# A change to a kernel

A Trainium2 kernel in raw Bass for eight cores. Each change is traced through the code before it is run; then its result is given, and at the end why.

## The inputs

From the reference program:

~~~python
D_MODEL = 1024
BATCH = 8
SEQ = 2048
DEPTH = 4
DEC_BATCH = 128
DEC_SEQ = 8
PAST_LEN = 16384
N_MIXERS = 3
N_A = (DEPTH + 2) // 3
N_B = (DEPTH + 1) // 3
N_C = DEPTH // 3
CONV_W = 3
CHUNK = 128
B_HEADS = 4
B_HEAD_DIM = D_MODEL // B_HEADS
POOL_WINDOWS = (2, 4, 8, 16)
POOL_GROUPS = len(POOL_WINDOWS)
POOL_GROUP_DIM = D_MODEL // POOL_GROUPS
POOL_STATE = max(POOL_WINDOWS) - 1
D_FF = 2816
EPS = 1e-6
def setup_inputs(seed: int = 0) -> dict:
    key = jax.random.key(seed)
    ks = jax.random.split(key, 24)
    nrm = lambda k, shape, s: jax.random.normal(k, shape, jnp.float32) * s
    D = D_MODEL
    return {
        "x_prompt": nrm(ks[0], (BATCH, SEQ, D), 1.0),
        "x_sample": nrm(ks[1], (DEC_BATCH, DEC_SEQ, D), 1.0),
        "state_shortconv": nrm(ks[2], (N_A, DEC_BATCH, CONV_W - 1, D), 1.0),
        "state_pool": nrm(ks[3], (N_C, DEC_BATCH, POOL_STATE, D), 1.0),
        "state_ffnconv": nrm(ks[4], (DEPTH, DEC_BATCH, CONV_W - 1, D_FF), 1.0),
        "g_mix": 1.0 + nrm(ks[5], (DEPTH, D), 0.05),
        "g_ffn": 1.0 + nrm(ks[6], (DEPTH, D), 0.05),
        "g_final": 1.0 + nrm(ks[7], (D,), 0.05),
        "a_w_in": nrm(ks[8], (N_A, D, 3 * D), D ** -0.5),
        "a_conv": nrm(ks[9], (N_A, CONV_W, D), CONV_W ** -0.5),
        "a_w_out": nrm(ks[10], (N_A, D, D), D ** -0.5),
        "b_w_in": nrm(ks[11], (N_B, D, 2 * D), D ** -0.5),
        "b_g_v": 1.0 + nrm(ks[12], (N_B, D), 0.05),
        "b_w_s": nrm(ks[13], (N_B, B_HEADS, CHUNK, CHUNK), CHUNK ** -0.5),
        "b_bias": 1.0 + nrm(ks[14], (N_B, B_HEADS, CHUNK), 0.1),
        "b_w_out": nrm(ks[15], (N_B, D, D), D ** -0.5),
        "c_w_group": nrm(ks[16], (N_C, POOL_GROUPS, POOL_GROUP_DIM, POOL_GROUP_DIM), POOL_GROUP_DIM ** -0.5),
        "c_scale": 1.0 + nrm(ks[17], (N_C, D), 0.1),
        "f_w_up": nrm(ks[18], (DEPTH, D, 2 * D_FF), D ** -0.5),
        "f_conv": nrm(ks[19], (DEPTH, CONV_W, D_FF), CONV_W ** -0.5),
        "f_conv_b": nrm(ks[20], (DEPTH, D_FF), 0.02),
        "f_w_down": nrm(ks[21], (DEPTH, D_FF, D), D_FF ** -0.5),
    }
~~~

## The kernel

This version passes the check below. Parts that the changes do not touch are left out, as marked.

~~~python
from contextlib import ExitStack
import numpy as np
import concourse.bass as bass
import concourse.mybir as mybir
from concourse.bass_utils import run_bass_kernel_spmd
F32 = mybir.dt.float32
BF16 = mybir.dt.bfloat16
ALU = mybir.AluOpType
AF = mybir.ActivationFunctionType
D = 1024
KC = 8
DFF = 2816
MC = 22
DEPTH = 4
EPS = 1e-6
SEQ = 2048
NSEQ = 16
DSEQ = 8
TP = 1024
T0 = TP + NSEQ * DSEQ
NCORES = 8
WIN = (2, 4, 8, 16)
PV_GM = 0
PV_GF = 32
PV_GFIN = 64
PV_AC = 72
PV_CS = 120
PV_FC = 128
PV_FB = 392
PV_N = 480
def _kp(w, cols):
    k = w.shape[0] // 128
    return np.ascontiguousarray(w[:, cols].reshape(k, 128, -1).transpose(1, 0, 2))
LANES = ((0, 512), (512, 512), (1024, 128))
RING = 132
NLOADSEM = 16
def load_plan():
    plan = []
    for i in range(DEPTH):
        kind = i % 3
        if kind == 0:
            plan += [("ain", i, jc, 24) for jc in range(KC)]
            plan += [("out", i, q, 16) for q in range(4)]
        elif kind == 1:
            plan += [("bv", i, h, 32) for h in range(2)]
            plan += [("bu", i, q, 16) for q in range(4)]
            plan += [("out", i, q, 16) for q in range(4)]
        else:
            plan.append(("cg", i, 0, 16))
        plan += [("up", i, m, 16) for m in range(MC)]
        plan += [("dn", i, mo, 22) for mo in range(KC)]
    return plan
def pack_stream(inp):
    parts = []
    for kind, i, x, _ in load_plan():
# ... lines 56 to 73 left out
    return np.concatenate(parts, axis=1)
class Piece:
    __slots__ = ("kind", "key", "eng", "us", "info", "after", "left", "nexts", "rank", "takes", "gives",
                 "signals", "start", "end", "ready", "load", "order", "frees", "late")
    def __init__(self, kind, key, eng, us, rank, info):
        self.kind, self.key, self.eng, self.us, self.rank, self.info = kind, key, eng, us, rank, info
        self.after, self.nexts, self.late = [], [], []
        self.takes = self.gives = self.load = None
        self.signals = ()
        self.frees, self.order = False, None
        self.start = self.end = self.ready = 0.0
class Order:
    def __init__(self):
        self.pieces = []
        self.by = {}
        self.nth = {}
        self.loads = load_plan()
        self.first_load = {(k, i, x): j for j, (k, i, x, _) in enumerate(self.loads)}
    def add(self, kind, key, eng, us, after=(), rank=5, takes=None, gives=None, signals=(), load=None, late=(), **info):
        p = Piece(kind, key, eng, us, rank, info)
        p.takes, p.gives, p.signals, p.load = takes, gives, signals, load
        p.after = [a for a in after if a is not None]
        p.late = list(late)
        self.pieces.append(p)
        self.by[(kind,) + key] = p
        return p
    def lanes(self):
        mm = (0.2158, 0.2158, 0.0558)
        self.tail = [None, None, None]
        self.kept = {}
        for pi in range(2):
            for t in range(3 if pi == 0 else 2):
                self.lane(pi, t, mm[t])
    def pe(self, kind, key, us, t, **kw):
        p = self.add(kind, key, "pe", us, rank=(1, 3, 2)[t], t=t, **kw)
        if self.tail[t] is not None:
            p.after.append(self.tail[t])
        self.tail[t] = p
        return p
    def cost(self, t, wide, narrow):
        return wide if t < 2 else narrow
    def lane(self, pi, t, mm):
        sq = []
        for c in range(KC):
            ld = self.add("xin", (pi, c, t), "sp", self.cost(t, 0.8, 0.25),
                          after=[self.by.get(("yst", pi - 1, c, t))], rank=t, signals=(f"xin{c}_{t}",), pi=pi, c=c, t=t)
            sq.append(ld)
        self.squares(pi, "m0", t, sq)
        for i in range(DEPTH):
            kind = i % 3
            name = f"m{i}"
            if kind == 0:
                h = self.norm(pi, name, t, PV_GM + i * 8, "h")
                inner = self.conv(pi, i, t, "ain", KC, h, mm)
                res = self.outs(pi, i, t, "out", inner, mm, KC)
            elif kind == 1:
                h = self.norm(pi, name, t, PV_GM + i * 8, "h")
                inner = self.spatial(pi, i, t, h, mm)
                res = self.outs(pi, i, t, "out", inner, mm, KC)
            else:
                h = self.norm(pi, name, t, PV_GM + i * 8, "pool")
                res = self.groups(pi, i, t, h, mm)
            self.squares(pi, f"f{i}", t, res)
            h = self.norm(pi, f"f{i}", t, PV_GF + i * 8, "h")
            inner = self.conv(pi, i, t, "up", MC, h, mm)
            res = self.outs(pi, i, t, "dn", inner, mm, MC)
            self.squares(pi, f"m{i + 1}", t, res)
        self.norm(pi, f"m{DEPTH}", t, PV_GFIN, "y")
    def squares(self, pi, name, t, src):
        key = (pi, name, t)
        both = self.by.get(("res", pi, 2, "cg", 7, t)) if name == "f2" else None
        last = None
        for c in range(KC):
            s = self.add("sq", key + (c,), "act", self.cost(t, 0.55, 0.23), after=[src[c]], rank=1 if c == 7 else 4,
                         takes="sq" if 0 < c < 7 else None, signals=("sq",), c=c, t=t, name=name, pi=pi,
                         src=src[c].kind, skey=src[c].key)
            if c == 0:
                last = s
            elif c < 7:
                last = self.add("acc", key + (c,), "dve", self.cost(t, 0.75, 0.35), after=[last, s, both if c == 6 else None],
                                rank=3 if c == 6 else 4, gives=s, signals=("acc",), c=c, t=t, pi=pi, name=name)
        self.add("stat", key, "pe", self.cost(t, 0.43, 0.12), after=[last, s], rank=0, takes="st",
                 signals=("grp",), t=t)
    def norm(self, pi, name, t, goff, where):
        key = (pi, name, t)
        rs = self.add("rsq", key, "act", self.cost(t, 3.9, 3.2), after=[self.by[("stat",) + key]], rank=0,
                      gives=self.by[("stat",) + key], signals=("ln", "rs"), t=t)
        out = []
        before = None
        for c in range(KC):
            if where == "pool":
                hin = self.add("phin", (pi, t, c), "act", 0.2, after=[self.by.get(("phout",) + self.before_lane(pi, t) + (c,))],
                               rank=2, takes="hf", signals=("phin",), pi=pi, t=t, c=c)
                g = c // 2
                us = self.cost(t, 2.9 if g else 2.3, 1.0 + 0.35 * (g + 1))
                p = self.add("pool", (pi, t, c), "dve", us, after=[rs, hin, before], rank=4, signals=("nrm",),
                             key3=key, pi=pi, t=t, c=c, goff=goff)
                self.add("phout", (pi, t, c), "act", 0.2, after=[p], rank=2, gives=hin, signals=("phout",), pi=pi, t=t, c=c)
            else:
                p = self.add("nrm", key + (c,), "dve", self.cost(t, 0.75, 0.35), after=[rs, before],
                             rank=4, signals=("nrm",), where=where, c=c, t=t, goff=goff, pi=pi)
                if where == "y":
                    self.add("yst", (pi, c, t), "sp", 2.0, after=[p], rank=t, signals=(f"yst{c}_{t}",), pi=pi, c=c, t=t)
            before = p
            out.append(p)
        return out
    def before_lane(self, pi, t):
        if t == 2:
            return (None, 2)
        return (pi, 0) if t == 1 else (pi - 1, 1)
    def conv(self, pi, i, t, kind, count, h, mm):
        inner = []
        for m in range(count):
# ... lines 187 to 257 left out
    def outs(self, pi, i, t, kind, inner, mm, nk):
        res = []
        cuts = ((0, 8),) if nk == KC else ((0, 8), (8, 15), (15, 22))
        for mo in range(KC):
# ... lines 262 to 269 left out
                    first = g
                g.info["first"] = first
            g.frees = kind == "dn" or mo % 2 == 1
            res.append(self.add("res", key, "dve", self.cost(t, 0.7, 0.3), after=[g], rank=1 if mo == 7 else 3, gives=first,
                                signals=("res",), t=t, mo=mo, scale=None, grp=first, last=g))
        return res
    def groups(self, pi, i, t, d, mm):
        res = []
        for c in range(KC):
            key = (pi, i, "cg", c, t)
            g = self.pe("cg", key, 2 * mm, after=[d[c | 1]], takes="O", signals=("grp",),
                        load=(pi, self.first_load["cg", i, 0]), t=t, c=c, pi=pi)
            g.frees = c == 7
            res.append(self.add("res", key, "dve", self.cost(t, 0.75, 0.35), after=[g], rank=1 if c == 7 else 3, gives=g,
                                signals=("res",), t=t, mo=c, scale=PV_CS + c, grp=g, last=g))
        return res
    def arrange(self):
        pools = {"E": [0, 1], "L": [2, 3, 4], "O": [5, 6], "st": [7], "gt": [0, 1, 2], "sq": [0, 1], "hf": [0, 1]}
# ... lines 288 to 290 left out
        self.nloads = 2 * npass
# ... lines 292 to 299 left out
                if p.frees:
                    users[p.load] += 1
        self.at_tile, pos = [], 0
        for j in range(self.nloads):
            n = self.loads[j % npass][3]
            if pos + n > RING:
                pos = 0
            self.at_tile.append(pos)
            pos += n
        self.load_after = [None] * self.nloads
        used_up = [None] * self.nloads
        nextload, oldest = 0, 0
        dma_free = 3.0
        engines = {k: 0.0 for k in ("pe", "act", "dve", "sp")}
        waiting = {k: [] for k in engines}
        self.order = {k: [] for k in engines}
        running = []
        now = 0.0
        for p in self.pieces:
            if p.left == 0:
                waiting[p.eng].append(p)
        left = len(self.pieces)
        def shares_room(a, b):
            na, nb = self.loads[a % npass][3], self.loads[b % npass][3]
            return self.at_tile[a] < self.at_tile[b] + nb and self.at_tile[b] < self.at_tile[a] + na
        while left:
# ... lines 326 to 334 left out
            for eng in engines:
                if engines[eng] > now + 1e-9:
                    continue
                best = None
                for p in waiting[eng]:
                    if p.ready > now + 1e-9:
                        continue
# ... lines 342 to 344 left out
                        continue
                    if p.takes is not None and not any(f[0] <= now + 1e-9 for f in free[p.takes]):
                        continue
                    rank = (p.rank, p.ready)
                    if best is None or rank < best[0]:
                        best = (rank, p)
                if best is None:
                    continue
                p = best[1]
                waiting[eng].remove(p)
                if p.takes is not None:
                    f = min(free[p.takes])
                    free[p.takes].remove(f)
                    held[p] = (p.takes, f[1])
                    p.info["place"], p.info["before"] = f[1], f[2]
                p.start, p.end = now, max([now + p.us] + [q.end + 0.3 for q in p.late])
                p.order = len(self.order[eng])
                self.order[eng].append(p)
                engines[eng] = p.end
                running.append(p)
            ahead = [e for e in engines.values() if e > now + 1e-9]
            ahead += [p.end for p in running if p.end > now + 1e-9]
            for eng in engines:
                for p in waiting[eng]:
                    if p.ready > now + 1e-9:
                        ahead.append(p.ready)
                    if p.load is not None and landed[p.load] is not None and landed[p.load] > now + 1e-9:
                        ahead.append(landed[p.load])
                    if p.takes is not None:
                        ahead += [f[0] for f in free[p.takes] if f[0] > now + 1e-9]
            assert ahead, ("stuck", now, left, [(p.kind, p.key) for e in waiting for p in waiting[e]][:12])
            now = min(ahead)
            done = [p for p in running if p.end <= now + 1e-9]
            running = [p for p in running if p.end > now + 1e-9]
            for p in done:
# ... lines 380 to 388 left out
                for q in p.nexts:
                    q.left -= 1
                    q.ready = max(q.ready, p.end + (0.0 if q.eng == p.eng else 0.1))
                    if q.left == 0:
                        waiting[q.eng].append(q)
        self.span = now
        for eng, order in self.order.items():
# ... lines 396 to 400 left out
    def count(self, ev, kind, *key):
        return self.nth[ev, kind, key]
    def of(self, p, ev):
        return self.nth[ev, p.kind, p.key]
def fm(v):
    n = v.shape[-1] // 128
    a = v.reshape(v.shape[:-1] + (n, 128))
    return np.moveaxis(a, -1, 0)
def pack_pvec(inp):
    pv = np.zeros((128, PV_N), np.float32)
    pv[:, PV_GM:PV_GM + 32] = fm(inp["g_mix"]).reshape(128, 32)
    pv[:, PV_GF:PV_GF + 32] = fm(inp["g_ffn"]).reshape(128, 32)
    pv[:, PV_GFIN:PV_GFIN + 8] = fm(inp["g_final"]).reshape(128, 8)
    pv[:, PV_AC:PV_AC + 48] = fm(inp["a_conv"]).reshape(128, 48)
    pv[:, PV_CS:PV_CS + 8] = fm(inp["c_scale"]).reshape(128, 8)
    pv[:, PV_FC:PV_FC + 264] = fm(inp["f_conv"]).reshape(128, 264)
    pv[:, PV_FB:PV_FB + 88] = fm(inp["f_conv_b"]).reshape(128, 88)
    return pv
def pack_pbc(inp):
    pb = np.zeros((128, 2048), np.float32)
    pb[:, 0:1024] = np.broadcast_to(inp["b_g_v"][0][None, :], (128, 1024))
    bias = inp["b_bias"][0]
    pb[:, 1024:1536] = np.broadcast_to(bias.reshape(1, 512), (128, 512))
    bs = np.tile(bias[:, 0:8], (1, 16))
    pb[:, 1536:2048] = np.broadcast_to(bs.reshape(1, 512), (128, 512))
    return pb
FREES = {"vcp": "vcp", "gmul": "gmul", "amul": "mul", "head": "hout", "umul": "mul", "vn": "vn", "sb": "sb",
         "bmul": "mul", "res": "res", "rsq": "ln", "acc": "acc", "phout": "phout"}
class Waits:
    def __init__(self, eng, sems):
        self.eng = eng
        self.sems = sems
        self.seen = {}
    def wait_ge(self, name, value):
        if value > self.seen.get(name, 0):
            self.eng.wait_ge(self.sems[name], value)
            self.seen[name] = value
def build_nc(ncols):
    nc = bass.Bass("TRN2", target_bir_lowering=False)
    def din(name, shape):
        return nc.dram_tensor(name, list(shape), F32, kind="ExternalInput").ap()
    def dout(name, shape):
        return nc.dram_tensor(name, list(shape), F32, kind="ExternalOutput").ap()
# ... lines 444 to 446 left out
    st_f = din("st_f", (128, DEPTH, MC, 34))
    st_p = din("st_p", (128, KC, 255))
    pvec = din("pvec", (128, PV_N))
    pbc = din("pbc", (128, 2048))
# ... lines 451 to 457 left out
    O = Order()
    O.lanes()
    O.arrange()
    of, by = O.of, O.by
    loads = O.loads
    npass = len(loads)
    with ExitStack() as es:
        def sb(name, shape, dt=F32):
            return es.enter_context(nc.sbuf_tensor(name, list(shape), dt))
        X = sb("X", (128, KC, T0))
        H = sb("H", (128, KC, T0), BF16)
        IN = [sb(f"IN{t}", (128, MC * n), BF16) for t, (_, n) in enumerate(LANES)]
        WR = sb("WR", (128, RING * 128), BF16)
        G = [sb(f"G{r}", (128, 514)) for r in range(3)]
        T = [sb(f"T{r}", (128, 512)) for r in range(3)]
        SQ = [sb(f"SQ{r}", (128, 512)) for r in range(2)]
        ACC = sb("ACC", (128, T0))
        RS = sb("RS", (128, T0))
        POOLSC = sb("POOLSC", (128, 1936))
        STA = sb("STA", (128, 2, KC, 34))
        STF = sb("STF", (128, DEPTH, MC, 34))
        STP = sb("STP", (128, KC, 255))
        PV = sb("PV", (128, PV_N))
        PBC = sb("PBC", (128, 1536))
        VNF = sb("VNF", (128, D))
        ONES = sb("ONES", (128, 128), BF16)
        CORR = sb("CORR", (128, 4, 16))
        IOT = sb("IOT", (128, 16))
        WMT = sb("WMT", (128, 4, 128), BF16)
        WMTS = sb("WMTS", (128, 4, 128), BF16)
        SS = sb("SS", (128, 9, 4))
        EPSB = sb("EPSB", (128, 1))
        WIN0 = sb("WIN0", (128, 1))
        JUNK = sb("JUNK", (128, 2, 512), BF16)
        PS = es.enter_context(nc.psum_tensor("PS", [128, 8, 512], F32))
        INNER = [IN[t][:, :].rearrange("p (m t) -> p m t", m=MC) for t in range(3)]
        VN = [IN[t][:, 8 * n:16 * n].rearrange("p (n f) -> p n f", f=D) for t, (_, n) in enumerate(LANES)]
        WMF = IN[1][:, 4096:5120].bitcast(F32).rearrange("p (h t) -> p h t", h=4)
        WMSF = IN[1][:, 5120:6144].bitcast(F32).rearrange("p (h t) -> p h t", h=4)
        HFR = [POOLSC[:, 528 * r:528 * (r + 1)] for r in range(2)]
        HFS = [POOLSC[:, 528 * r + 1:528 * r + 369].rearrange("p (s t) -> p s t", s=NSEQ) for r in range(2)]
        WSUM = POOLSC[:, 1056:1568]
        WSUMS = [POOLSC[:, o:o + 368].rearrange("p (s t) -> p s t", s=NSEQ) for o in (1056, 1568)]
        GVB = PBC[:, 0:1024]
        BB = PBC[:, 1024:1536].rearrange("p (h t) -> p h t", h=4)
# ... lines 503 to 536 left out
        S = {n: es.enter_context(nc.semaphore(f"s_{n}")) for n in names}
        block = es.enter_context(nc.Block())
        def pvc(off):
            return PV[:, off:off + 1]
        def sample(ap):
            return ap.rearrange("p (s t) -> p s t", t=DSEQ)
        def place_free(w, p):
            q = p.info["before"]
            if q is not None:
                w.wait_ge(FREES[q.kind], of(q, FREES[q.kind]))
        def kept_before(w, p, conv):
            d = p.info
            pi, t = O.before_lane(d["pi"], d["t"])
            q = by.get(("hout", pi, d["i"], conv, d["m"], t))
            w.wait_ge("d_sta" if conv == "ain" else "d_stf", 16)
            if q is not None:
                w.wait_ge("hout", of(q, "hout"))
        def chunk_normed(w, pi, name, t, c):
            p = by.get(("nrm", pi, name, t, c))
            w.wait_ge("nrm", of(p, "nrm"))
        def pe_program(e):
            w = Waits(e, S)
            def weights(p, k):
                j = p.load
                w.wait_ge(f"w{j % NLOADSEM}", 16 * (j // NLOADSEM + 1))
                lo = O.at_tile[j] * 128
                return WR[:, lo:lo + loads[j % npass][3] * 128].rearrange("p (k n) -> p k n", k=k)
            for p in O.order["pe"]:
# ... lines 565 to 601 left out
                elif p.kind == "bv":
                    wv = weights(p, KC)
                    c0 = d["nt"] * 128
                    for k in range(KC):
                        chunk_normed(w, d["pi"], "m1", t, k)
                        ins = e.matmul(PS[:, d["place"], :], lhsT=H[:, k, c0:c0 + 128], rhs=wv[:, k, :],
                                       start=k == 0, stop=k == KC - 1)
                    ins.then_inc(S["grp"], 1)
                elif p.kind == "bs":
                    dc = d["dc"]
                    w.wait_ge("const", 5)
                    wm = WMT if t < 2 else WMTS
                    for a, nt in enumerate(d["tiles"]):
                        w.wait_ge("vn", O.count("vn", "vn", d["pi"], nt))
                        ins = e.matmul(PS[:, d["place"], a * 128:(a + 1) * 128], lhsT=VN[t][:, a, dc * 128:(dc + 1) * 128],
                                       rhs=wm[:, dc // 2, :], start=True, stop=True)
                    ins.then_inc(S["grp"], 1)
                elif p.kind == "cg":
                    c = d["c"]
                    g, eh = c // 2, c % 2
                    wv = weights(p, 8)
                    for ch in range(2):
                        w.wait_ge("nrm", O.count("nrm", "pool", d["pi"], t, 2 * g + ch))
                        ins = e.matmul(PS[:, d["place"], 0:n], lhsT=wv[:, 2 * g + ch, eh * 128:(eh + 1) * 128],
                                       rhs=H[:, 2 * g + ch, t0:t0 + n], start=ch == 0, stop=ch == 1)
                    ins.then_inc(S["grp"], 1)
        def act_program(e):
            w = Waits(e, S)
            for p in O.order["act"]:
# ... lines 631 to 634 left out
                    place_free(w, p)
                if p.kind == "sq":
                    c = d["c"]
                    if d["src"] == "xin":
                        w.wait_ge(f"xin{c}_{t}", 16 * (d["pi"] + 1))
                    else:
                        w.wait_ge("res", O.count("res", "res", *d["skey"]))
                    if c == 0:
                        dst = ACC[:, t0:t0 + n]
                    elif c < 7:
                        dst = SQ[d["place"]][:, 0:n]
                    else:
                        dst = H[:, 7, t0:t0 + n]
                    e.activation(out=dst, in_=X[:, c, t0:t0 + n], func=AF.Square).then_inc(S["sq"], 1)
                elif p.kind == "rsq":
                    rs = RS[:, t0:t0 + n]
                    st = by[("stat",) + p.key]
                    w.wait_ge("const", 2)
                    w.wait_ge("grp", of(st, "grp"))
                    e.activation(out=rs, in_=PS[:, st.info["place"], 0:n], func=AF.Ln, bias=EPSB[:, 0:1],
                                 scale=1.0 / D).then_inc(S["ln"], 1)
                    w.wait_ge("ln", of(p, "ln"))
                    e.activation(out=rs, in_=rs, func=AF.Exp, scale=-0.5).then_inc(S["rs"], 1)
                elif p.kind == "head":
                    i, m, g = d["i"], d["m"], d["place"]
# ... lines 660 to 666 left out
                    else:
                        kept = st[:, 2:34].rearrange("p (s t) -> p s t", t=2)
                        gs = G[g][:, 0:160].rearrange("p (s t) -> p s t", t=10)
                        halo, body, src, new = gs[:, :, 0:2], gs[:, :, 2:10], sample(bank), sample(bank)[:, :, 6:8]
                    e.copy(out=halo, in_=kept).then_inc(S["hin"], 1)
                    w.wait_ge("grp", of(grp, "grp"))
                    e.copy(out=body, in_=src)
                    e.activation(out=T[g][:, 0:n], in_=bank, func=AF.Identity, bias=pvc(PV_FB + i * 22 + m),
                                 scale=pvc(PV_FC + i * 66 + 44 + m)).then_inc(S["idn"], 1)
                    w.wait_ge("hin", of(p, "hin"))
                    e.copy(out=kept, in_=new).then_inc(S["hout"], 1)
                elif p.kind == "silu":
                    g = d["slot"].info["place"]
                    w.wait_ge("tap2", O.count("tap2", "taps", *p.key))
                    e.activation(out=T[g][:, 0:n], in_=T[g][:, 0:n], func=AF.Silu).then_inc(S["silu"], 1)
                elif p.kind == "vcp":
                    g = d["place"]
# ... lines 684 to 748 left out
        def dve_program(e):
# ... lines 750 to 758 left out
            def stepped(ins):
                ins.then_inc(S["pstep"], 1)
                nstep[0] += 1
                w.wait_ge("pstep", nstep[0])
            def taps(p, g, w0, w1):
# ... lines 764 to 771 left out
                e.scalar_tensor_tensor(out=ta, in0=g1, scalar=w1, in1=ta, op0=ALU.mult,
                                       op1=ALU.add).then_inc(S["tap1"], 1)
                w.wait_ge("tap1", of(p, "tap1"))
                e.scalar_tensor_tensor(out=ta, in0=g0, scalar=w0, in1=ta, op0=ALU.mult,
                                       op1=ALU.add).then_inc(S["tap2"], 1)
            for p in O.order["dve"]:
# ... lines 778 to 782 left out
                if p.kind == "acc":
                    c = d["c"]
                    s = by[("sq",) + p.key]
                    w.wait_ge("sq", of(s, "sq"))
                    if c == 1:
                        w.wait_ge("sq", O.count("sq", "sq", *p.key[:3], 0))
                    else:
                        w.wait_ge("acc", O.count("acc", "acc", *p.key[:3], c - 1))
                    if c == 6 and d["name"] == "f2":
                        w.wait_ge("grp", O.count("grp", "cg", d["pi"], 2, "cg", 7, t))
                    acc = ACC[:, t0:t0 + n]
                    dst = acc if c < 6 else H[:, 6, t0:t0 + n]
                    e.tensor_tensor(out=dst, in0=acc, in1=SQ[s.info["place"]][:, 0:n], op=ALU.add).then_inc(S["acc"], 1)
                elif p.kind == "nrm":
                    c = d["c"]
                    x = X[:, c, t0:t0 + n]
                    w.wait_ge("rs", O.count("rs", "rsq", *p.key[:3]))
                    dst = H[:, c, t0:t0 + n] if d["where"] == "h" else x
                    e.scalar_tensor_tensor(out=dst, in0=x, scalar=pvc(d["goff"] + c), in1=RS[:, t0:t0 + n],
                                           op0=ALU.mult, op1=ALU.mult).then_inc(S["nrm"], 1)
                elif p.kind == "pool":
                    c = d["c"]
# ... lines 805 to 807 left out
                    x, rs, h = X[:, c, t0:t0 + n], RS[:, t0:t0 + n], H[:, c, t0:t0 + n]
                    w.wait_ge("phin", O.count("phin", "phin", *p.key))
                    w.wait_ge("rs", O.count("rs", "rsq", *d["key3"]))
                    w.wait_ge("corr", 2)
                    if t < 2:
# ... lines 813 to 827 left out
                    else:
# ... lines 829 to 837 left out
                        ins = e.scalar_tensor_tensor(out=sample(h), in0=cur[:, :, 15:23], scalar=1.0 / win,
                                                     in1=hf[:, :, 15:23], op0=ALU.mult, op1=ALU.subtract)
                    ins.then_inc(S["nrm"], 1)
                elif p.kind == "res":
                    x = X[:, d["mo"], t0:t0 + n]
                    bank = PS[:, d["grp"].info["place"], 0:n]
                    w.wait_ge("grp", of(d["last"], "grp"))
                    if d["scale"] is None:
                        ins = e.tensor_tensor(out=x, in0=bank, in1=x, op=ALU.add)
                    else:
                        ins = e.scalar_tensor_tensor(out=x, in0=bank, scalar=pvc(d["scale"]), in1=x,
                                                     op0=ALU.mult, op1=ALU.add)
                    ins.then_inc(S["res"], 1)
                elif p.kind == "gmul":
                    g = d["slot"].info["place"]
                    grp = by[("mm",) + p.key + (1,)]
                    bank = PS[:, grp.info["place"], 0:n]
                    w.wait_ge("grp", of(grp, "grp"))
                    w.wait_ge("vcp", of(d["slot"], "vcp"))
                    if t < 2:
                        ins = e.tensor_tensor(out=G[g][:, 2:514], in0=bank, in1=T[g][:, 0:n], op=ALU.mult)
                    else:
                        ins = e.tensor_tensor(out=G[g][:, 0:160].rearrange("p (s t) -> p s t", t=10)[:, :, 2:10],
                                              in0=sample(bank), in1=sample(T[g][:, 0:n]), op=ALU.mult)
                    ins.then_inc(S["gmul"], 1)
                elif p.kind == "amul":
                    g, m = d["slot"].info["place"], d["m"]
                    grp = by[("mm",) + p.key + (2,)]
                    off = PV_AC + d["i"] // 3 * 24 + m
                    w.wait_ge("idn", O.count("idn", "aid", *p.key))
                    taps(p, g, pvc(off), pvc(off + 8))
                    w.wait_ge("tap2", of(p, "tap2"))
                    w.wait_ge("grp", of(grp, "grp"))
                    e.tensor_tensor(out=INNER[t][:, m, :], in0=PS[:, grp.info["place"], 0:n], in1=T[g][:, 0:n],
                                    op=ALU.mult).then_inc(S["mul"], 1)
                elif p.kind == "taps":
                    off = PV_FC + d["i"] * 66 + d["m"]
                    w.wait_ge("idn", O.count("idn", "head", *p.key))
                    taps(p, d["slot"].info["place"], pvc(off), pvc(off + 22))
                elif p.kind == "umul":
# ... lines 878 to 913 left out
                elif p.kind == "bmul":
                    g, dc = d["slot"].info["place"], d["dc"]
                    grp = by[("mm",) + p.key + (0,)]
                    w.wait_ge("grp", of(grp, "grp"))
                    w.wait_ge("sb", of(d["slot"], "sb"))
                    e.tensor_tensor(out=INNER[t][:, dc, :], in0=PS[:, grp.info["place"], 0:n], in1=T[g][:, 0:n],
                                    op=ALU.mult).then_inc(S["mul"], 1)
        def pool_program(e):
            w = Waits(e, S)
            def load(j):
                a = loads[j % npass][3] * 128
                lo = O.at_tile[j] * 128
                src = sum(x[3] for x in loads[:j % npass]) * 128
                if O.load_after[j] is not None:
                    w.wait_ge("grp", of(O.load_after[j], "grp"))
                e.dma_start(out=WR[:, lo:lo + a].rearrange("p (a b) -> p a b", a=2),
                            in_=wstream[:, src:src + a].rearrange("p (a b) -> p a b", a=2)
                            ).then_inc(S[f"w{j % NLOADSEM}"], 16)
# ... lines 932 to 937 left out
            e.iota(IOT[:, :], [[1, 16]], base=1, channel_multiplier=0,
                   allow_small_or_imprecise_dtypes=True).then_inc(S["const"], 1)
            e.memset(HFR[0][:, 0:1], 0.0)
            e.memset(HFR[1][:, 0:1], 0.0).then_inc(S["const"], 1)
            w.wait_ge("d_wm", 16)
            e.affine_select(out=WMT[:, :, :], in_=WMF[:, :, :], pattern=[[0, 4], [1, 128]], compare_op=ALU.is_ge,
                            fill=0.0, base=0, channel_multiplier=-1)
            w.wait_ge("d_wms", 16 * NSEQ)
            e.affine_select(out=WMTS[:, :, :], in_=WMSF[:, :, :], pattern=[[0, 4], [1, 128]], compare_op=ALU.is_ge,
                            fill=0.0, base=0, channel_multiplier=-1).then_inc(S["const"], 1)
            for j in range(first, O.nloads):
                load(j)
        def sp_program(e):
            w = Waits(e, S)
            e.dma_start(out=PV[:, :], in_=pvec[:, :]).then_inc(S["d_pv"], 16)
            constants = opened = False
            for p in O.order["sp"]:
                d = p.info
                pi, c, t = d["pi"], d["c"], d["t"]
                t0, n = LANES[t]
                if not constants and t > 0:
                    constants = True
                    e.dma_start(out=STA[:, :, :, :], in_=st_a[:, :, :, :]).then_inc(S["d_sta"], 16)
                    e.dma_start(out=WMF, in_=wsT[:, :, :]).then_inc(S["d_wm"], 16)
                    w.wait_ge("blank", 1)
                    for s in range(NSEQ):
                        e.dma_start(out=WMSF[8 * s:8 * s + 8, :, 8 * s:8 * s + 8],
                                    in_=wsT[0:8, :, 0:8]).then_inc(S["d_wms"], 16)
                    e.dma_start(out=STF[:, :, :, :], in_=st_f[:, :, :, :]).then_inc(S["d_stf"], 16)
                    e.dma_start(out=PBC[:, :], in_=pbc[:, 0:1536]).then_inc(S["d_pbc"], 16)
                    e.dma_start(out=STP[:, :, :], in_=st_p[:, :, :]).then_inc(S["d_stp"], 16)
                if p.kind == "xin":
                    if pi > 0:
                        w.wait_ge(f"yst{c}_{t}", 16 * pi)
                    src = xT[:, c, pi * TP + t0:pi * TP + t0 + n] if t < 2 else xsT[:, c, :]
                    e.dma_start(out=X[:, c, t0:t0 + n], in_=src).then_inc(S[f"xin{c}_{t}"], 16)
                else:
                    if not opened:
                        opened = True
                        w.wait_ge("vn", O.count("vn", "vn", 0, 8))
                        e.dma_start(out=o_cv[:, :], in_=VNF[:, :]).then_inc(S["d_cv"], 16)
                    col = pi * TP + t0 if t < 2 else SEQ
                    w.wait_ge("nrm", O.count("nrm", "nrm", pi, f"m{DEPTH}", t, c))
                    e.dma_start(out=yT[:, c, col:col + n], in_=X[:, c, t0:t0 + n]).then_inc(S[f"yst{c}_{t}"], 16)
            w.wait_ge("hout", max(v for (ev, _, _), v in O.nth.items() if ev == "hout"))
            w.wait_ge("phout", max(v for (ev, _, _), v in O.nth.items() if ev == "phout"))
            e.dma_start(out=o_a[:, :, :, :], in_=STA[:, :, :, :]).then_inc(S["d_oa"], 16)
            e.dma_start(out=o_f[:, :, :, :], in_=STF[:, :, :, :]).then_inc(S["d_of"], 16)
            e.dma_start(out=o_p[:, :, :], in_=STP[:, :, :]).then_inc(S["d_op"], 16)
            for name in ("d_cv", "d_oa", "d_of", "d_op"):
                w.wait_ge(name, 16)
            for c in range(KC):
                for t in range(3):
                    w.wait_ge(f"yst{c}_{t}", 32 if t < 2 else 16)
        block.tensor(pe_program)
        block.scalar(act_program)
# ... lines 994 to 997 left out
_NC_CACHE = {}
def kernel(**inp):
# ... lines 1000 to 1002 left out
    pbc = pack_pbc(inp)
# ... lines 1004 to 1025 left out
    res = run_bass_kernel_spmd(nc, in_maps, core_ids=list(range(NCORES)))
    B = NCORES
# ... lines 1028 to 1036 left out
    def unfm(a):
        a = np.moveaxis(a, 0, -1)
        a = np.swapaxes(a, -3, -2)
        return a.reshape(a.shape[:-2] + (-1,))
# ... lines 1041 to 1048 left out
        of = unfm(r["o_f"])
# ... lines 1050 to 1057 left out
~~~

## The check

Each version is built for the chip and then run in the instruction-level simulator with its race detector on. The run must end, and the outputs must be finite and agree with the reference within bounds. A version can fail by a data race, a semaphore race, a deadlock, NaN or inf, wrong values, a read of memory that it has not written, or a refusal by the build. The simulator fills memory that was never written with NaN and refuses most reads of bytes that still belong to an earlier tile.

## Change 1, to the kernel above

~~~diff
--- before.py
+++ after.py
@@ -34,6 +34,9 @@
 LANES = ((0, 512), (512, 512), (1024, 128))
 RING = 132
 NLOADSEM = 16
+LEAD = 64
+SLAG = 48
+SPASS = 0
 def load_plan():
     plan = []
     for i in range(DEPTH):
@@ -74,13 +77,13 @@
     return np.concatenate(parts, axis=1)
 class Piece:
     __slots__ = ("kind", "key", "eng", "us", "info", "after", "left", "nexts", "rank", "takes", "gives",
-                 "signals", "start", "end", "ready", "load", "order", "frees", "late")
+                 "signals", "start", "end", "ready", "load", "order", "frees", "late", "lands")
     def __init__(self, kind, key, eng, us, rank, info):
         self.kind, self.key, self.eng, self.us, self.rank, self.info = kind, key, eng, us, rank, info
         self.after, self.nexts, self.late = [], [], []
         self.takes = self.gives = self.load = None
         self.signals = ()
-        self.frees, self.order = False, None
+        self.frees, self.order, self.lands = False, None, 0.0
         self.start = self.end = self.ready = 0.0
 class Order:
     def __init__(self):
@@ -89,11 +92,12 @@
         self.nth = {}
         self.loads = load_plan()
         self.first_load = {(k, i, x): j for j, (k, i, x, _) in enumerate(self.loads)}
-    def add(self, kind, key, eng, us, after=(), rank=5, takes=None, gives=None, signals=(), load=None, late=(), **info):
+    def add(self, kind, key, eng, us, after=(), rank=5, takes=None, gives=None, signals=(), load=None, late=(), lands=0.0, **info):
         p = Piece(kind, key, eng, us, rank, info)
         p.takes, p.gives, p.signals, p.load = takes, gives, signals, load
         p.after = [a for a in after if a is not None]
         p.late = list(late)
+        p.lands = lands
         self.pieces.append(p)
         self.by[(kind,) + key] = p
         return p
@@ -102,7 +106,7 @@
         self.tail = [None, None, None]
         self.kept = {}
         for pi in range(2):
-            for t in range(3 if pi == 0 else 2):
+            for t in range(3 if pi == SPASS else 2):
                 self.lane(pi, t, mm[t])
     def pe(self, kind, key, us, t, **kw):
         p = self.add(kind, key, "pe", us, rank=(1, 3, 2)[t], t=t, **kw)
@@ -115,8 +119,10 @@
     def lane(self, pi, t, mm):
         sq = []
         for c in range(KC):
-            ld = self.add("xin", (pi, c, t), "sp", self.cost(t, 0.8, 0.25),
-                          after=[self.by.get(("yst", pi - 1, c, t))], rank=t, signals=(f"xin{c}_{t}",), pi=pi, c=c, t=t)
+            last = self.by.get(("ogrp", 0, DEPTH - 1, "dn", KC - 1, t, 15)) if pi else None
+            kept = [self.by["phout", 0, u, KC - 1] for u in range(3) if ("phout", 0, u, KC - 1) in self.by] if pi and c == 7 else []
+            ld = self.add("xin", (pi, c, t), "sp", 0.45, lands=self.cost(t, 4.0, 2.5), after=[last] + kept, rank=t,
+                          signals=(f"xin{c}_{t}",), pi=pi, c=c, t=t, last=last, kept=kept)
             sq.append(ld)
         self.squares(pi, "m0", t, sq)
         for i in range(DEPTH):
@@ -143,9 +149,10 @@
         key = (pi, name, t)
         both = self.by.get(("res", pi, 2, "cg", 7, t)) if name == "f2" else None
         last = None
+        behind = self.by.get(("stat", 0, f"m{DEPTH}", t)) if name == "m0" and pi else None
         for c in range(KC):
-            s = self.add("sq", key + (c,), "act", self.cost(t, 0.55, 0.23), after=[src[c]], rank=1 if c == 7 else 4,
-                         takes="sq" if 0 < c < 7 else None, signals=("sq",), c=c, t=t, name=name, pi=pi,
+            s = self.add("sq", key + (c,), "act", self.cost(t, 0.55, 0.23), after=[src[c], behind], rank=1 if c == 7 else 4,
+                         takes="sq" if 0 < c < 7 else None, signals=("sq",), c=c, t=t, name=name, pi=pi, behind=behind,
                          src=src[c].kind, skey=src[c].key)
             if c == 0:
                 last = s
@@ -156,13 +163,14 @@
                  signals=("grp",), t=t)
     def norm(self, pi, name, t, goff, where):
         key = (pi, name, t)
-        rs = self.add("rsq", key, "act", self.cost(t, 3.9, 3.2), after=[self.by[("stat",) + key]], rank=0,
-                      gives=self.by[("stat",) + key], signals=("ln", "rs"), t=t)
+        behind = self.by.get(("nrm", 0, f"m{DEPTH}", t, KC - 1)) if name == "m0" and pi else None
+        rs = self.add("rsq", key, "act", self.cost(t, 3.9, 3.2), after=[self.by[("stat",) + key], behind], rank=0,
+                      gives=self.by[("stat",) + key], signals=("ln", "rs"), t=t, behind=behind)
         out = []
         before = None
         for c in range(KC):
             if where == "pool":
-                hin = self.add("phin", (pi, t, c), "act", 0.2, after=[self.by.get(("phout",) + self.before_lane(pi, t) + (c,))],
+                hin = self.add("phin", (pi, t, c), "act", 0.2, after=[self.by["stat", pi, name, t], self.by.get(("phout",) + self.before_lane(pi, t) + (c,))],
                                rank=2, takes="hf", signals=("phin",), pi=pi, t=t, c=c)
                 g = c // 2
                 us = self.cost(t, 2.9 if g else 2.3, 1.0 + 0.35 * (g + 1))
@@ -173,7 +181,7 @@
                 p = self.add("nrm", key + (c,), "dve", self.cost(t, 0.75, 0.35), after=[rs, before],
                              rank=4, signals=("nrm",), where=where, c=c, t=t, goff=goff, pi=pi)
                 if where == "y":
-                    self.add("yst", (pi, c, t), "sp", 2.0, after=[p], rank=t, signals=(f"yst{c}_{t}",), pi=pi, c=c, t=t)
+                    self.add("yst", (pi, c, t), "sp", 0.45, lands=4.0, after=[p], rank=t, signals=(f"yst{c}_{t}",), pi=pi, c=c, t=t)
             before = p
             out.append(p)
         return out
@@ -270,8 +278,9 @@
                     first = g
                 g.info["first"] = first
             g.frees = kind == "dn" or mo % 2 == 1
-            res.append(self.add("res", key, "dve", self.cost(t, 0.7, 0.3), after=[g], rank=1 if mo == 7 else 3, gives=first,
-                                signals=("res",), t=t, mo=mo, scale=None, grp=first, last=g))
+            res.append(self.add("res", key, "dve", self.cost(t, 0.7, 0.3),
+                                after=[g, self.by.get(("yst", 0, mo, t)) if pi and i == 0 else None], rank=1 if mo == 7 else 3, gives=first,
+                                signals=("res",), t=t, mo=mo, scale=None, grp=first, last=g, pi=pi, i=i))
         return res
     def groups(self, pi, i, t, d, mm):
         res = []
@@ -281,7 +290,7 @@
                         load=(pi, self.first_load["cg", i, 0]), t=t, c=c, pi=pi)
             g.frees = c == 7
             res.append(self.add("res", key, "dve", self.cost(t, 0.75, 0.35), after=[g], rank=1 if c == 7 else 3, gives=g,
-                                signals=("res",), t=t, mo=c, scale=PV_CS + c, grp=g, last=g))
+                                signals=("res",), t=t, mo=c, scale=PV_CS + c, grp=g, last=g, pi=pi, i=i))
         return res
     def arrange(self):
         pools = {"E": [0, 1], "L": [2, 3, 4], "O": [5, 6], "st": [7], "gt": [0, 1, 2], "sq": [0, 1], "hf": [0, 1]}
@@ -300,10 +309,13 @@
                 if p.frees:
                     users[p.load] += 1
         self.at_tile, pos = [], 0
+        self.position = [0]
+        at = [0, 0, 0 if SPASS == 0 else sum(x[3] for x in self.loads)]
         for j in range(self.nloads):
             n = self.loads[j % npass][3]
             if pos + n > RING:
                 pos = 0
+            self.position.append(self.position[-1] + n)
             self.at_tile.append(pos)
             pos += n
         self.load_after = [None] * self.nloads
@@ -335,6 +347,7 @@
             for eng in engines:
                 if engines[eng] > now + 1e-9:
                     continue
+                turn = (1 if at[0] - at[1] < LEAD else 3, 2, 1.5 if max(at[:2]) - at[2] > SLAG else 4)
                 best = None
                 for p in waiting[eng]:
                     if p.ready > now + 1e-9:
@@ -345,7 +358,7 @@
                         continue
                     if p.takes is not None and not any(f[0] <= now + 1e-9 for f in free[p.takes]):
                         continue
-                    rank = (p.rank, p.ready)
+                    rank = (turn[p.info["t"]] if p.load is not None else p.rank, p.ready)
                     if best is None or rank < best[0]:
                         best = (rank, p)
                 if best is None:
@@ -357,10 +370,12 @@
                     free[p.takes].remove(f)
                     held[p] = (p.takes, f[1])
                     p.info["place"], p.info["before"] = f[1], f[2]
-                p.start, p.end = now, max([now + p.us] + [q.end + 0.3 for q in p.late])
+                p.start, p.end = now, max([now + p.us + p.lands] + [q.end + 0.3 for q in p.late])
+                if p.load is not None:
+                    at[p.info["t"]] = self.position[p.load]
                 p.order = len(self.order[eng])
                 self.order[eng].append(p)
-                engines[eng] = p.end
+                engines[eng] = p.end - p.lands
                 running.append(p)
             ahead = [e for e in engines.values() if e > now + 1e-9]
             ahead += [p.end for p in running if p.end > now + 1e-9]
@@ -540,6 +555,13 @@
             return PV[:, off:off + 1]
         def sample(ap):
             return ap.rearrange("p (s t) -> p s t", t=DSEQ)
+        def rows_in(pi, t, c):
+            t0, n = LANES[t]
+            if pi == 0 or t == 2:
+                return X[:, c, t0:t0 + n]
+            if c == 7:
+                return HFR[t][:, 16:528]
+            return IN[t][:, (8 + 2 * c) * n:(10 + 2 * c) * n].bitcast(F32)
         def place_free(w, p):
             q = p.info["before"]
             if q is not None:
@@ -635,8 +657,12 @@
                     place_free(w, p)
                 if p.kind == "sq":
                     c = d["c"]
+                    src = X[:, c, t0:t0 + n]
                     if d["src"] == "xin":
-                        w.wait_ge(f"xin{c}_{t}", 16 * (d["pi"] + 1))
+                        src = rows_in(d["pi"], t, c)
+                        if d["behind"] is not None:
+                            w.wait_ge("grp", of(d["behind"], "grp"))
+                        w.wait_ge(f"xin{c}_{t}", 16 * d["pi"] + 16 if t < 2 else 16)
                     else:
                         w.wait_ge("res", O.count("res", "res", *d["skey"]))
                     if c == 0:
@@ -645,11 +671,13 @@
                         dst = SQ[d["place"]][:, 0:n]
                     else:
                         dst = H[:, 7, t0:t0 + n]
-                    e.activation(out=dst, in_=X[:, c, t0:t0 + n], func=AF.Square).then_inc(S["sq"], 1)
+                    e.activation(out=dst, in_=src, func=AF.Square).then_inc(S["sq"], 1)
                 elif p.kind == "rsq":
                     rs = RS[:, t0:t0 + n]
                     st = by[("stat",) + p.key]
                     w.wait_ge("const", 2)
+                    if d["behind"] is not None:
+                        w.wait_ge("nrm", of(d["behind"], "nrm"))
                     w.wait_ge("grp", of(st, "grp"))
                     e.activation(out=rs, in_=PS[:, st.info["place"], 0:n], func=AF.Ln, bias=EPSB[:, 0:1],
                                  scale=1.0 / D).then_inc(S["ln"], 1)
@@ -798,6 +826,8 @@
                     x = X[:, c, t0:t0 + n]
                     w.wait_ge("rs", O.count("rs", "rsq", *p.key[:3]))
                     dst = H[:, c, t0:t0 + n] if d["where"] == "h" else x
+                    if p.key[1] == "m0":
+                        x = rows_in(d["pi"], t, c)
                     e.scalar_tensor_tensor(out=dst, in0=x, scalar=pvc(d["goff"] + c), in1=RS[:, t0:t0 + n],
                                            op0=ALU.mult, op1=ALU.mult).then_inc(S["nrm"], 1)
                 elif p.kind == "pool":
@@ -843,7 +873,10 @@
                     bank = PS[:, d["grp"].info["place"], 0:n]
                     w.wait_ge("grp", of(d["last"], "grp"))
                     if d["scale"] is None:
-                        ins = e.tensor_tensor(out=x, in0=bank, in1=x, op=ALU.add)
+                        old = rows_in(d["pi"], t, d["mo"]) if p.key[1:3] == (0, "out") else x
+                        if d["pi"] and t < 2:
+                            w.wait_ge(f"yst{d['mo']}_{t}", 16)
+                        ins = e.tensor_tensor(out=x, in0=bank, in1=old, op=ALU.add)
                     else:
                         ins = e.scalar_tensor_tensor(out=x, in0=bank, scalar=pvc(d["scale"]), in1=x,
                                                      op0=ALU.mult, op1=ALU.add)
@@ -939,42 +972,47 @@
                    allow_small_or_imprecise_dtypes=True).then_inc(S["const"], 1)
             e.memset(HFR[0][:, 0:1], 0.0)
             e.memset(HFR[1][:, 0:1], 0.0).then_inc(S["const"], 1)
+            for j in range(first, first + 12):
+                load(j)
             w.wait_ge("d_wm", 16)
             e.affine_select(out=WMT[:, :, :], in_=WMF[:, :, :], pattern=[[0, 4], [1, 128]], compare_op=ALU.is_ge,
                             fill=0.0, base=0, channel_multiplier=-1)
             w.wait_ge("d_wms", 16 * NSEQ)
             e.affine_select(out=WMTS[:, :, :], in_=WMSF[:, :, :], pattern=[[0, 4], [1, 128]], compare_op=ALU.is_ge,
                             fill=0.0, base=0, channel_multiplier=-1).then_inc(S["const"], 1)
-            for j in range(first, O.nloads):
+            for j in range(first + 12, O.nloads):
                 load(j)
         def sp_program(e):
             w = Waits(e, S)
             e.dma_start(out=PV[:, :], in_=pvec[:, :]).then_inc(S["d_pv"], 16)
-            constants = opened = False
+            seen = opened = False
             for p in O.order["sp"]:
                 d = p.info
                 pi, c, t = d["pi"], d["c"], d["t"]
                 t0, n = LANES[t]
-                if not constants and t > 0:
-                    constants = True
+                if t == 1 and not seen:
+                    seen = True
                     e.dma_start(out=STA[:, :, :, :], in_=st_a[:, :, :, :]).then_inc(S["d_sta"], 16)
+                if not opened and (pi > 0 or p.kind == "yst" or (t == 2 and c == 7)):
+                    opened = True
+                    e.dma_start(out=STF[:, :, :, :], in_=st_f[:, :, :, :]).then_inc(S["d_stf"], 16)
+                    e.dma_start(out=PBC[:, :], in_=pbc[:, 0:1536]).then_inc(S["d_pbc"], 16)
                     e.dma_start(out=WMF, in_=wsT[:, :, :]).then_inc(S["d_wm"], 16)
+                    e.dma_start(out=STP[:, :, :], in_=st_p[:, :, :]).then_inc(S["d_stp"], 16)
                     w.wait_ge("blank", 1)
                     for s in range(NSEQ):
                         e.dma_start(out=WMSF[8 * s:8 * s + 8, :, 8 * s:8 * s + 8],
                                     in_=wsT[0:8, :, 0:8]).then_inc(S["d_wms"], 16)
-                    e.dma_start(out=STF[:, :, :, :], in_=st_f[:, :, :, :]).then_inc(S["d_stf"], 16)
-                    e.dma_start(out=PBC[:, :], in_=pbc[:, 0:1536]).then_inc(S["d_pbc"], 16)
-                    e.dma_start(out=STP[:, :, :], in_=st_p[:, :, :]).then_inc(S["d_stp"], 16)
                 if p.kind == "xin":
-                    if pi > 0:
-                        w.wait_ge(f"yst{c}_{t}", 16 * pi)
+                    if pi > 0 and t < 2:
+                        w.wait_ge("grp", of(d["last"], "grp"))
+                        for q in d["kept"]:
+                            w.wait_ge("phout", of(q, "phout"))
                     src = xT[:, c, pi * TP + t0:pi * TP + t0 + n] if t < 2 else xsT[:, c, :]
-                    e.dma_start(out=X[:, c, t0:t0 + n], in_=src).then_inc(S[f"xin{c}_{t}"], 16)
+                    e.dma_start(out=rows_in(pi, t, c), in_=src).then_inc(S[f"xin{c}_{t}"], 16)
                 else:
-                    if not opened:
-                        opened = True
-                        w.wait_ge("vn", O.count("vn", "vn", 0, 8))
+                    if t == 2 and c == 0:
+                        w.wait_ge("vn", O.count("vn", "vn", SPASS, 8))
                         e.dma_start(out=o_cv[:, :], in_=VNF[:, :]).then_inc(S["d_cv"], 16)
                     col = pi * TP + t0 if t < 2 else SEQ
                     w.wait_ge("nrm", O.count("nrm", "nrm", pi, f"m{DEPTH}", t, c))
~~~

### Trace

1. Hunks in order.
   - New constants `LEAD`, `SLAG`, `SPASS = 0`.
   - `Piece`/`add` gain `lands`.
   - `lane`: `xin` of pass 1 follows the last `dn` group and, for c == 7, the `phout` pieces, instead of `yst`.
   - `squares`/`norm`: a `behind` piece for pass 1 `m0`; `phin` follows `stat`.
   - `yst` gets `lands`; layer 0 `res` of pass 1 follows `yst`.
   - `arrange`: `position`, `at`, `turn` alter PE priority.
   - `rows_in`: pass 1 rows go to `IN[t]` slots 8 to 21 and `HFR[t]`.
   - `sq`, `nrm` and `res` use it; `sq`, `rsq` and `res` gain new waits.
   - Pool: twelve loads move before the `affine_select` pair.
   - SP: the constant DMAs move; `xin` and `o_cv` waits change.

2. Shapes of `rows_in`. For c = 0, `IN[t][:, 8n:10n]` with n = 512 is bf16 4096 to 5120, giving 512 fp32 values. For c = 3 it is 14n to 16n; for c = 6, 20n to 22n, and `IN[t]` is `MC * n` = 22n wide. Row 7 is `HFR[t][:, 16:528]`, 512 fp32 inside 528. Byte offsets are multiples of four within the tensor. `WMF` already uses the same kind of bitcast. All operands stay SBUF, legal for ScalarE, VectorE and DMA; no space is added.

3. Can the pass 1 DMA overwrite `IN[t]` still being read? SP runs `w.wait_ge("grp", of(d["last"], "grp"))`, where `last` is `("ogrp", 0, 3, "dn", 7, t, 15)`. The cuts are (0,8), (8,15), (15,22), so this key fits the final cut of the final row, although the line that names `ogrp` is left out. The Trainium skill's TensorE page says matmuls complete in program order, so this increment covers earlier `dn` reads of the lane. A missing key would make `of(None)` raise; the printed lines do not show that.

4. Can `conv` of layer 0 in pass 1 overwrite the held rows? `ain` runs `count` = 8, so `INNER[t]` receives m = 0 to 7, bf16 0 to 4096, just below row 0 at 4096. The first writer of slot 8 is `up` m = 8. That needs H from `f0`, whose squares wait on all eight layer 0 `res` pieces, the last readers of `rows_in`. The held rows are finished by then.

5. Row 7 and `HFR`. In pass 0 both `hf` slots serve the pool pieces of three lanes. For c == 7, SP waits on `phout` (0, u, 7) for u = 0, 1, 2; each follows pool piece 7 of its lane, and ACT runs in order. The write begins at column 16, so the zero column `HFR[r][:, 0:1]` survives.

6. Could lane 0 in pass 1 layer 2 use `HFR[1]` while lane 1 still holds row 7 there? The `hf` pool does not know of the row. Layer 0 streams 8·24 + 4·16 + 22·16 + 8·22 = 784 tiles, and the ring holds 132. A load waits `of(O.load_after[j], "grp")`, a last user across lanes. Lane 0's layer 1 `dn` therefore needs lane 1 far past layer 0's `out`. ACT reaches lane 0's `phin` after its `m2` squares, because `phin` now follows `stat` in the schedule, and those squares waited on `res`. The chain is by semaphore, so this closes.

7. Early pass 1 squares. c = 0 writes ACC, c = 1 to 6 write SQ, c = 7 writes `H[:, 7]`. The wait on `behind` = `stat` (0, "m4", t) follows the last ACC reader (acc 6) and the matmul reading H rows 6 and 7. Earlier H readers on PE are also complete. The DVE `acc` pieces wait on `sq`, so they inherit this.

8. RS. Pass 1 `rsq` waits `nrm` (0, "m4", t, 7); the `before` chain puts c = 0 to 6 earlier on DVE, which is strict FIFO. `nrm` has key (pi, name, t, c), so `p.key[1] == "m0"` tests the right field. It reads the held rows after `rs`, which ACT issues after eight `sq` pieces that each waited on `xin`. The reads see landed data.

9. X. The pass 0 final norm is in place and `yst` stores it. The next writer is pass 1 layer 0 `res`, which waits `yst{mo}_{t}` at 16. The second `yst` increment comes only after the pass 1 final norm, so the wait cannot be met by another DMA. `p.key[1:3] == (0, "out")` picks only layer 0; layer 3 `out` has i = 3. After that `res`, X holds the residual. For pass 0 `rows_in` returns X itself.

10. `xin` semaphores: pass 0 reaches 16, pass 1 reaches 32. The pass 1 DMA issues after a `dn` group that depends on pass 0's waits at 16, so no increments mix. Lane 2 waits 16, having only pass 0.

11. SP order and cycles. Pass 0 `xin` pieces are all ready at once with rank t, so lanes go 0, 1, 2. `STA` is issued before the first lane 1 row, and the other constants before `xin` (0, 7, 2). The only wait there is `blank`. Its setter is left out, but nothing printed moves it, and the twelve loads come after the left-out opening of the Pool program. New waits `grp`, `phout`, `nrm` and `yst` are all present as `after` edges, so the scheduled order is topological. `o_cv` waits `vn` (0, 8), which precedes lane 2's final norm.

12. Pool. Does moving twelve loads let `up` overwrite `WMF`? `WMF` is `IN[1]` slots 8 and 9, `WMSF` slots 10 and 11, first overwritten by `up` m = 8, load 8 + 4 + 8 = 20. `first` is left out; five 24-tile loads make 120, and the sixth wraps, so a value near 5 fits, with loads 5 to 16 moved. Load 17 onward still follows both selects, so m = 8 keeps the same issue position behind them. The skill warns that Pool order is no barrier between Q7 cores; this dependence has the same form as before, and a guard in `umul` would be in left-out lines. Loads 5 to 16 need only layer 0 PE groups, not `const` 5, which `bs` in layer 1 awaits. No cycle appears.

13. `arrange`. `turn` is read only when `p.load is not None`, and such pieces carry `t`; `position` has one entry per load plus one. It changes priority, not dependencies. `engines[eng] = p.end - p.lands` frees SP early while dependents still use `p.end`. At run time semaphores enforce landing. The loads' semaphore reuse, sixteen apart, spans at least 256 tiles against a ring of 132, so an old load is consumed first.

14. Weighing. The riskiest new access is row 7 in `HFR[t]`, invisible to the `hf` pool; the `phout` waits close its start and the ring's `grp` waits close its end. The next is the moved Pool loads, which leave the load of m = 8 behind both selects as before. Residual doubt lies in `first`, the `ogrp` key and the slot scheduler, all left out. No printed line leads to a failure, so the forecast is a pass.

Verdict before the run: it passes the check (chance of passing: 80 in 100).

### Result

The version passed the check. It also gave the right result on a Trainium2 chip.

## Why change 1 passed

A near version failed with a data race:

~~~text
RaceCondition: Single-core race (core 0)
WRITE(H) without proper synchronization with prior op READ(H) which is PE instruction #8576, but this WRITE is only synchronized with PE instructions through #8574.
Prior Instruction I-9935 :  PE Matmult out=[dt.float32@PS_set+3584:[[4096, 128], [1, 512]]] in=[dt.bfloat16@H_set+8576:[[9216, 128], [1, 512]], dt.bfloat16@ONES_set:[[128, 128], [1, 128]]] start_tensor_calc=False stop_tensor_calc=True tile_size=(128, 128) tile_position=(0, 0)  update:S[s_grp]++1
[cut]
~~~

From that version to this one (the hunks that bear on the fault; 7 others are left out):

~~~diff
--- before.py
+++ after.py
@@ -148,7 +150,8 @@
         both = self.by.get(("res", pi, 2, "cg", 7, t)) if name == "f2" else None
         last = None
+        behind = self.by.get(("stat", 0, f"m{DEPTH}", t)) if name == "m0" and pi else None
         for c in range(KC):
-            s = self.add("sq", key + (c,), "act", self.cost(t, 0.55, 0.23), after=[src[c]], rank=1 if c == 7 else 4,
-                         takes="sq" if 0 < c < 7 else None, signals=("sq",), c=c, t=t, name=name, pi=pi,
+            s = self.add("sq", key + (c,), "act", self.cost(t, 0.55, 0.23), after=[src[c], behind], rank=1 if c == 7 else 4,
+                         takes="sq" if 0 < c < 7 else None, signals=("sq",), c=c, t=t, name=name, pi=pi, behind=behind,
                          src=src[c].kind, skey=src[c].key)
             if c == 0:
@@ -651,4 +661,6 @@
                     if d["src"] == "xin":
                         src = rows_in(d["pi"], t, c)
+                        if d["behind"] is not None:
+                            w.wait_ge("grp", of(d["behind"], "grp"))
                         w.wait_ge(f"xin{c}_{t}", 16 * d["pi"] + 16 if t < 2 else 16)
                     else:
~~~

The change lets pass 1 rows land before pass 0's final norm is stored. In the kernel before it, `xin` waited for `yst`, hence `nrm`, `rs` and pass 0's last `stat`, so a pass 1 square could not start early. Now `xin` waits only for the last `dn` group, and row 7 also for `phout`. The `stat` matmuls come after that group and still read H, while the c = 7 square writes `dst = H[:, 7, t0:t0 + n]`. What restores the order is `w.wait_ge("grp", of(d["behind"], "grp"))`, with `behind` the pass 0 `stat` of `m4`; `squares` adds the matching `after` edge.

The near version lacks both. Its message shows PE #8576 reading H at 8576 = 7·1152 + 512, row 7 of lane 1, with ONES, into 3584 = 7·512, bank 7, the `st` place: that is a `stat` matmul. The write is covered only through #8574. The writer is not named, but of the printed writers of H row 7 only lane 1's c = 7 square in pass 1 can follow that read without waiting for a later `stat`. The message does not say what #8574 is, only that it comes before the read.

The rule is from the message and code: a write must be ordered after the last reader, as by a wait that reaches, directly or through another engine, its increment or a later PE matmul's; a wait on an earlier PE group does not cover it.

The trace in hindsight. Step 7 decided it: it names the `stat` wait and the matmul reading H rows 6 and 7, the read in the near version's message. Step 14 ranked row 7 in `HFR[t]` as riskier; the near run points to H instead. The recounted figures hold: 784 tiles in a layer 0 pass, load 20 for `up` m = 8, at least 256 tiles over sixteen loads. Steps 3, 12 and 13 leaned on left-out lines: the `ogrp` key, `first` (near 5 is a guess) and the slot scheduler. The result settles that the key exists and that no race or deadlock was met with the real `first`; its value remains unprinted.

To carry over. When a prefetch wait is moved from a late event to an earlier one, list every scratch buffer the early consumer writes, here `H[:, 7]` among others, and check that a wait still reaches that buffer's last reader.
